# A change to a kernel

A Trainium2 kernel in raw Bass. Each change is traced through the code before it is run; then its result is given, and at the end why.

## The inputs

From the reference program:

~~~python
D_MODEL = 1024
BATCH = 1
SEQ = 1024
DEPTH = 1
SB_HEAD_DIM = 64
SB_WIDTH = D_MODEL // 4
SB_HEADS = SB_WIDTH // SB_HEAD_DIM
SB_BLOCK = 128
DN_HEAD_DIM = 128
DN_WIDTH = D_MODEL // 2
DN_HEADS = DN_WIDTH // DN_HEAD_DIM
DN_CONV = 4
DN_CHUNK = 64
HG_VAL_DIM = 64
HG_KEY_DIM = 64
HG_WIDTH = D_MODEL // 4
HG_HEADS = HG_WIDTH // HG_VAL_DIM
HG_KEY_WIDTH = HG_HEADS * HG_KEY_DIM
HG_CHUNK = 16
D_MIX = SB_WIDTH + DN_WIDTH + HG_WIDTH
SPLIT_SIZES = (SB_WIDTH, SB_WIDTH, SB_WIDTH,
               3 * DN_WIDTH, DN_WIDTH, DN_HEADS, DN_HEADS,
               HG_KEY_WIDTH, HG_KEY_WIDTH, HG_WIDTH, HG_WIDTH)
D_IN_PROJ = sum(SPLIT_SIZES)
D_FF = -(-8 * D_MODEL // (3 * 256)) * 256
EPS = 1e-6
kernel_name = "hybrid_sb_gdn_hgrn2_trunk"
_drawn_inputs = setup_inputs
def setup_inputs(seed: int = 0) -> dict:
    key = jax.random.key(seed)
    ks = jax.random.split(key, 20)
    f32 = jnp.float32
    def gain(k, shape):
        return 1.0 + 0.02 * jax.random.normal(k, shape, f32)
    dt = jnp.exp(jax.random.uniform(ks[6], (DEPTH, DN_HEADS), f32, math.log(1e-3), math.log(1e-1)))
    return {
        "x": jax.random.normal(ks[0], (BATCH, SEQ, D_MODEL), f32),
        "norm1": gain(ks[1], (DEPTH, D_MODEL)),
        "w_in": jax.random.normal(ks[2], (DEPTH, D_MODEL, D_IN_PROJ), f32) * D_MODEL ** -0.5,
        "sb_gain": gain(ks[3], (DEPTH, SB_HEAD_DIM)),
        "dn_conv": jax.random.normal(ks[4], (DEPTH, DN_CONV, 3 * DN_WIDTH), f32) * DN_CONV ** -0.5,
        "dn_a_log": jnp.log(jax.random.uniform(ks[5], (DEPTH, DN_HEADS), f32, 1.0, 16.0)),
        "dn_dt_bias": dt + jnp.log(-jnp.expm1(-dt)),
        "dn_gain": gain(ks[7], (DEPTH, DN_HEAD_DIM)),
        "hg_lb_logits": 0.1 * jax.random.normal(ks[8], (DEPTH, HG_KEY_WIDTH), f32),
        "hg_gain": gain(ks[9], (DEPTH, HG_VAL_DIM)),
        "w_out": jax.random.normal(ks[10], (DEPTH, D_MIX, D_MODEL), f32) * D_MIX ** -0.5,
        "norm2": gain(ks[11], (DEPTH, D_MODEL)),
        "w_gate": jax.random.normal(ks[12], (DEPTH, D_MODEL, D_FF), f32) * D_MODEL ** -0.5,
        "w_up": jax.random.normal(ks[13], (DEPTH, D_MODEL, D_FF), f32) * D_MODEL ** -0.5,
        "w_down": jax.random.normal(ks[14], (DEPTH, D_FF, D_MODEL), f32) * D_FF ** -0.5,
        "final_norm": gain(ks[15], (D_MODEL,)),
    }
def setup_inputs(seed=0):
    import zlib
    import numpy as np
    out = dict(_drawn_inputs(seed))
    spreads = {}
    factors = {'norm1': 3.024,
     'sb_gain': 5.097,
     'dn_gain': 7.365,
     'hg_gain': 8.0,
     'norm2': 4.456,
     'final_norm': 2.861}
    for name, (base, spread) in spreads.items():
        noise = np.random.default_rng([zlib.crc32(name.encode()), seed]).standard_normal(out[name].shape)
        drawn = base * np.exp(spread * noise) if base else spread * noise
        out[name] = __import__('jax').numpy.asarray(drawn.astype(out[name].dtype))
    for name, factor in factors.items():
        out[name] = (out[name] * factor).astype(out[name].dtype)
    return out
~~~

## The kernel

This version passes the check below. Parts that the changes do not touch are left out, as marked.

~~~python
import concourse.bass as bass
from concourse import mybir
from contextlib import ExitStack
F32 = mybir.dt.float32
F32R = mybir.dt.float32r
BF16 = mybir.dt.bfloat16
I32 = mybir.dt.int32
ALU = mybir.AluOpType
ACT = mybir.ActivationFunctionType
AX = mybir.AxisListType
ds = bass.ds
P = 128
HALF = 512
EPS = 1e-6
LEVELS = 7
def trunk_program(nc, a, out):
    T, D = a["x"].shape[1:]
    F = a["w_gate"].shape[2]
    NT, KT, NF = T // P, D // P, F // P
    SBH = 4
    SBD = a["sb_gain"].shape[1]
    DNH = a["dn_a_log"].shape[1]
    HGD = a["hg_gain"].shape[1]
    SBW, DNW, HGW = SBH * SBD, DNH * P, D // 4
    NC = 3 * DNW // P
    C_DN = 3 * SBW
    C_Z = C_DN + 3 * DNW
    C_AB = C_Z + DNW
    C_HQ = C_AB + 2 * DNH
    C_HF, C_HI, C_HG = C_HQ + HGW, C_HQ + 2 * HGW, C_HQ + 3 * HGW
    def tile_of(kind, j, first, per_pass, at):
        return kind, first + j * P, per_pass * P, at + j * P
    Z_AT, G_AT, I_AT = 2 * DNW, 3 * DNW, 3 * DNW + HGW
    Q_AT, K_AT, HQ_AT, HF_AT, HK_AT = 0, DNH, 2 * DNH, 2 * DNH + 2, 2 * DNH + 4
# ... lines 35 to 41 stand in the diff
    W_FF = W_OUT + 2 * KT
    SB_AT = 3 * DNW + 2 * HGW
    TM = SB_AT + SBW
    UNITS = []
    for hp in range(2):
        for q in range(NT):
            for at in range(0, (q + 1) * P, HALF):
                for hh in range(2):
                    UNITS.append((hp, q, hh, at, min((q + 1) * P - at, HALF)))
    assert len(UNITS) == NH
    KINDS = [SLOTS[k // 2 % NS][0] for k in range(NH)]
    CONV = [kind == "conv" for kind in KINDS]
    GATED = [kind in ("conv", "swish", "swish_chan") for kind in KINDS]
    BY_DVE = [kind in ("swish", "swish_chan") for kind in KINDS]
    CHANNEL = [(NC // 2) * (k // 2 // NS) + (SLOTS[k // 2 % NS][1] - C_DN) // P if CONV[k] else -1 for k in range(NH)]
    IS_Q = [0 <= ch < DNH for ch in CHANNEL]
    IS_K = [DNH <= ch < 2 * DNH for ch in CHANNEL]
    IS_F = [kind == "chan" for kind in KINDS]
    TURNED = [kind in ("conv", "swish", "plain", "gate") for kind in KINDS]
    TOKM = [t and not q for t, q in zip(TURNED, IS_Q)]
    WHOLE = [not t for t in TURNED]
    ENDS = [hh == 1 and at + n == (q + 1) * P for hp, q, hh, at, n in UNITS]
    def before(items, k):
        return sum(1 for u in items[:max(k, 0)] if u)
    ntok, nend = before(TOKM, NH), before(ENDS, NH)
    tm_dram = nc.dram_tensor("projected_tm", [T, TM], F32, kind="Internal").ap()
    cm_dram = nc.dram_tensor("projected_cm", [HK_AT + 2, P, T], F32, kind="Internal").ap()
    gc_dram = nc.dram_tensor("decay_rows", [NT * DNH, P], F32, kind="Internal").ap()
# ... lines 70 to 76 left out
    with ExitStack() as ctx:
        sems = {}
# ... lines 79 to 82 left out
        act_h = sb("act_h", [P, KT, T], F32R)
        act_l = sb("act_l", [P, KT, T], F32R)
        w_h = sb("w_h", [P, 2, KT, P], F32R)
        w_l = sb("w_l", [P, 2, KT, P], F32R)
        with nc.sbuf_tensor("ff_wide", [P, 4, T], F32) as ff_wide:
            pass
        ff_h = sb("ff_h", [P, 2, T], F32R)
        ff_l = sb("ff_l", [P, 2, T], F32R)
# ... lines 91 to 115 left out
        AREA = 25600
        with nc.sbuf_tensor("below", [P, 10 * D], F32), nc.sbuf_tensor("turns", [P, 3, 2, 4, HALF], F32R) as turns:
            pass
# ... lines 119 to 124 stand in the diff
                    n *= s
                v = area[:, at[0]:at[0] + n]
                at[0] += n
                assert at[0] <= AREA, (at[0] / 256)
                if len(shape) == 2:
                    v = v.rearrange("p (a b) -> p a b", b=shape[1])
# ... lines 131 to 143 stand in the diff
            v = carve(2 * 4, HALF).rearrange("p (z k) c -> p z k c", z=2)
            return turns[:, n, 0], turns[:, n, 1], v[:, 1], v
        T2, T3, T4 = (high_low(n) for n in range(3))
        w_diff = carve(4, P)
        raw_2 = carve(2 * KT, P).rearrange("p (f k) c -> p f k c", f=2)
        tmp_2 = carve(HALF)
        tmp_0, tmp_1 = gain_row[:, 0:HALF], gain_row[:, HALF:]
        xn_2 = ff_wide[:, 0:2, :]
        junk_2 = T4[3][:, :, :, T - P - HALF:].rearrange("p z k c -> p (z k) c")
        T1 = (act_h[:, 0:4, HALF:], act_l[:, 0:4, HALF:], ff_wide[:, 2:4, :].rearrange("p f (k c) -> p (f k) c", c=HALF))
        lo_cols, hi_cols = slice(0, HALF), slice(HALF, T)
        MOVING = {"p1": (act_h[:, 0:4, lo_cols], act_l[:, 0:4, lo_cols]), "p2": (act_h[:, 4:8, lo_cols], act_l[:, 4:8, lo_cols]),
                  "p3": (act_h[:, 4:8, hi_cols], act_l[:, 4:8, hi_cols]), "p4": T4[0:2], "p5": T1[0:2], "p6": T2[0:2], "p7": T3[0:2]}
        last_h, last_l = (v.rearrange("p k c -> p (k c)").rearrange("p (f c) -> p f c", c=T) for v in T2[0:2])
# ... lines 158 to 164 stand in the diff
        keep, take, att, wt = (carve(2, HALF) for _ in range(4))
        rem = carve(2, T + 1)
        cv = carve(2, HALF)
        cs = carve(2, HALF)
        cact = carve(2, HALF)
        tm_stage = carve(2, 4, P)
        ab_t = cv[:, :, :].rearrange("p a b -> p (a b)")
        cw_rows = carve(P)
# ... lines 173 to 195 stand in the diff
        gate = carve(DNW + HGW)
        mix = carve(D)
        junk_dn = carve(DNH, P)
        junk_hg = carve(4, 64)
        banks = [ctx.enter_context(nc.psum_tensor(f"banks{i}", [P, 2, HALF], F32)) for i in range(4)]
# ... lines 201 to 206 left out
        for name in ("z_done", "keep_ready", "take_ready", "left_ready", "a_ready", "a_turned", "wt_ready", "av_done", "o_evac",
                     "mix_evac0", "mix_evac1", "conv_step", "conv_done", "sg_ready", "act_ready",
                     "tm_turned", "tm_ready", "tm_stored0", "tm_stored1", "cm_stored", "act_stored0", "act_stored1", "hk_stored0", "hk_stored1",
# ... lines 210 to 213 left out
        for name in """rows_loaded gains_loaded o_stored0 o_stored1 gr_loaded pa_loaded pb_loaded kt_loaded0 kt_loaded1 qt_loaded hin_loaded0 hin_loaded1
                gc_stored zeroed decay_dve decay_act decay_sums pre_act pre_dve
                x_done t_turned t_whole d_done ks_done qs_done h_p vn_done mt_done o_done su_done kdt_done hs_done kk_done kq_done ho_done m_turned
                f_ln hg_sq hg_r t_copied kdt vn act_high eb kde h_el dn_sq dn_r egr span
                r xy tt hs_new f_log h_b h_sc e_sub e_cut act_low s_new h_qe m at0 dn_t fin_dn fin_hg fin_sb
                qd at vb gated h_dl t_init qb kdc h_ke kd
# ... lines 220 to 232 left out
        def split_high(e, w, b, used=True):
            e.wait_ge(sems[f"w_loaded{b}"], 8 * (w - b) + 16)
            if used:
# ... lines 236 to 240 left out
        def dense_part(e, w, b, th, dst, first, last):
            if first == 0:
                e.wait_ge(sems["wl_ready"], w + 1)
            cols = slice(th * HALF, (th + 1) * HALF)
# ... lines 245 to 385 left out
        def first_act(e):
            for m, (w, th) in enumerate(FIRST_ORDER):
# ... lines 388 to 392 left out
                if w == W_AB:
                    e.activation(ab_t[0:8, th * HALF:(th + 1) * HALF], first_bank(m)[0:8, :], ACT.Copy).then_inc(sems["dense_evac"], 1)
# ... lines 395 to 467 left out
        def before_mixer_act(e):
            e.wait_ge(sems["q_sq"], before(IS_Q, NH))
            e.wait_ge(sems["k_sq"], before(IS_K, NH))
# ... lines 471 to 477 left out
        def before_mixer_dve(e):
            e.wait_ge(sems["q_sq"], before(IS_Q, NH))
            e.wait_ge(sems["decay_act"], 7)
            e.wait_ge(sems["pre_act"], 5)
            e.tensor_scalar(eps_q[:, :, :], ssq_qk[:, 0], EPS, P * EPS, ALU.add, ALU.mult).then_inc(sems["pre_dve"], 1)
            e.tensor_tensor(d_all[:, :, :], d_all[:, :, :], beta[:, :, :], ALU.mult).then_inc(sems["pre_dve"], 1)
            e.tensor_tensor(vbs[:, :, :], rk[:, :, :], beta[:, :, :], ALU.mult).then_inc(sems["pre_dve"], 1)
            e.wait_ge(sems["pre_dve"], 2)
            e.scalar_tensor_tensor(out=neg_d[:, :, :], in0=d_all[:, :, :], scalar=-1.0, in1=eg[:, :, :],
                                   op0=ALU.mult, op1=ALU.mult).then_inc(sems["pre_dve"], 1)
            e.wait_ge(sems["pre_dve"], 4)
# ... lines 489 to 498 left out
        def mix_free(e, k, th):
            last = k - 2 + th if k == NH else k - 2
            if last < 0:
                e.wait_ge(sems["dense_evac"], 2 * W_P1 - 1 + th)
            elif BY_DVE[last]:
                e.wait_ge(sems["act_ready"], before(GATED, last + 1))
            else:
                own = sum(1 for n in range(last % 2, last + 1, 2) if not BY_DVE[n])
                e.wait_ge(sems[f"mix_evac{last % 2}"], own)
        def mix_taken(e, k):
            e.wait_ge(sems[f"mix_evac{k % 2}"], sum(1 for n in range(k % 2, k + 1, 2) if not BY_DVE[n]))
# ... lines 510 to 515 stand in the diff
                reach(e, "act_ready", before(GATED, k + 1))
                e.dma_start(cm_dram[at, :, (k % 2) * HALF:(k % 2 + 1) * HALF], cact[:, k % 2, :]).then_inc(sems[f"act_stored{k % 2}"], 16)
            def store_forget(k):
                mix_taken(e, k)
                e.dma_start(cm_dram[HK_AT + k // 2 // NS, :, (k % 2) * HALF:(k % 2 + 1) * HALF], cs[:, k % 2, :]).then_inc(sems[f"hk_stored{k % 2}"], 16)
            def store_chan(k):
                s = k // 2
                i, at = s // NS, SLOTS[s % NS][3]
                if GATED[k]:
                    reach(e, "act_ready", before(GATED, k + 1))
# ... lines 526 to 528 left out
                e.dma_start(cm_dram[at + i:at + i + 1, :, :].rearrange("a p t -> p (a t)"),
                            raw[:, s % 2, 3:3 + T]).then_inc(sems["cm_stored"], 16)
            def store_tok(k):
                i, (kind, col, per, at) = k // 2 // NS, SLOTS[k // 2 % NS]
                at = (CHANNEL[k] - DNH) * P if kind == "conv" else per * i + at
                reach(e, "tm_ready", before(TOKM, k + 1))
                e.dma_start(tm_dram[(k % 2) * HALF:(k % 2 + 1) * HALF, at:at + P]
                            .rearrange("(j p) c -> p j c", p=P), tm_stage[:, k % 2]).then_inc(sems[f"tm_stored{k % 2}"], 16)
# ... lines 537 to 539 left out
                reach(e, "o_evac", u + 1)
                e.dma_start(tm_dram[q * P:(q + 1) * P, SB_AT + hp * P:SB_AT + (hp + 1) * P],
                            o_stage[:, u % 2]).then_inc(sems[f"o_stored{u % 2}"], 16)
# ... lines 543 to 548 stand in the diff
                    store_forget(k - 2)
                if 2 <= k < NH + 2 and WHOLE[k - 2] and k % 2 == 1:
                    store_chan(k - 2)
                if 4 <= k < NH + 4 and TOKM[k - 4]:
# ... lines 553 to 557 left out
        def mix_pe(e):
            e.wait_ge(sems["small_ready"], 6)
            e.wait_ge(sems["decay_dve"], 8)
            def scores(k):
                reach(e, "take_ready", k)
# ... lines 563 to 571 left out
                mm.then_inc(sems["z_done"], 1)
            def turn_weights(k):
# ... lines 574 to 578 left out
                mm.then_inc(sems["a_turned"], 1)
            def weigh(k):
# ... lines 581 to 590 left out
                mm.then_inc(sems["av_done"], 1)
            def turn(k):
                reach(e, "tm_ready", before(TOKM, k))
                reach(e, "q_sq", before(IS_Q, k))
                if GATED[k]:
                    reach(e, "act_ready", before(GATED, k + 1))
                    src = cact[:, k % 2, :]
                else:
                    mix_taken(e, k)
                    src = raw[:, k // 2 % 2, 3 + (k % 2) * HALF:3 + (k % 2 + 1) * HALF]
# ... lines 601 to 615 left out
        def mix_act(e):
# ... lines 617 to 637 left out
            def sticks(k):
                n = UNITS[k][4]
                reach(e, "z_done", k // 2 + 1)
# ... lines 641 to 643 left out
                e.activation(take[:, k % 2, 0:n], Z[k % 2][:, 0:n], ACT.Sigmoid, scale=SBD ** -0.5).then_inc(sems["take_ready"], 1)
            def weights(k):
                n = UNITS[k][4]
                reach(e, "a_turned", k + 1)
                reach(e, "av_done", k - 1)
                e.activation(wt[:, k % 2, 0:n], AT[k % 2][:, 0:n], ACT.Copy).then_inc(sems["wt_ready"], 1)
            def conv_gate(k):
                reach(e, "conv_done", before(CONV, k + 1))
                reach(e, "act_ready", before(GATED, k - 1))
                forgotten(k)
                e.activation(cs[:, k % 2, :], cv[:, k % 2, :], ACT.Sigmoid).then_inc(sems["sg_ready"], 1)
            def query_squares(k):
                reach(e, "tm_turned", before(TURNED, k + 1))
                reach(e, "q_sq", before(IS_Q, k))
# ... lines 658 to 661 left out
            def key_squares(k):
                reach(e, "tm_ready", before(TOKM, k + 1))
                reach(e, "q_sq", before(IS_Q, k))
                reach(e, "k_sq", before(IS_K, k))
# ... lines 666 to 678 left out
            for k in range(NH + 5):
# ... lines 680 to 687 left out
                if 1 <= k <= NH and CONV[k - 1]:
                    conv_gate(k - 1)
                if 3 <= k < NH + 3 and IS_Q[k - 3]:
                    query_squares(k - 3)
                if 4 <= k < NH + 4 and IS_K[k - 4]:
# ... lines 693 to 698 stand in the diff
                e.wait_ge(sems[f"tm_stored{half}"], 16 * (ntok // 2))
                e.wait_ge(sems[f"o_stored{half}"], 16 * (nend // 2))
                e.wait_ge(sems[f"act_stored{half}"], 16 * ((before(IS_Q, NH) + before(IS_K, NH)) // 2))
                e.wait_ge(sems[f"hk_stored{half}"], 16 * (before(IS_F, NH) // 2))
            e.wait_ge(sems["gc_stored"], 16)
            e.wait_ge(sems["q_sq"], before(IS_Q, NH))
            e.wait_ge(sems["k_sq"], before(IS_K, NH))
            e.wait_ge(sems["o_sq"], nend)
            e.wait_ge(sems["av_done"], NH)
        def mix_pool(e):
            def left_after(k):
                hp, q, hh, at, n = UNITS[k]
                reach(e, "left_ready", k + 1)
                reach(e, "take_ready", k + 1)
                reach(e, "a_turned", k - 1)
# ... lines 714 to 718 left out
        def mix_dve(e):
# ... lines 720 to 728 left out
            def convolve(k):
                s = k // 2
                n = before(CONV, k)
                ch = CHANNEL[k]
                at = (k % 2) * HALF
                mix_taken(e, k)
                reach(e, "sg_ready", before(GATED, k - 1))
                reach(e, "act_ready", before(GATED, k - 1))
                e.tensor_scalar(cv[:, k % 2], raw[:, s % 2, at + 3:at + 3 + HALF], cw[:, 3, ch:ch + 1], None, ALU.mult).then_inc(sems["conv_step"], 1)
                for tap in range(2, -1, -1):
                    e.wait_ge(sems["conv_step"], 3 * n + 3 - tap)
                    ins = e.scalar_tensor_tensor(out=cv[:, k % 2], in0=raw[:, s % 2, at + tap:at + tap + HALF],
                                                 scalar=cw[:, tap, ch:ch + 1], in1=cv[:, k % 2], op0=ALU.mult, op1=ALU.add)
                    ins.then_inc(sems["conv_step" if tap else "conv_done"], 1)
            def gated(k):
                s, kind = k // 2, KINDS[k]
                reach(e, "sg_ready", before(GATED, k + 1))
                dst = cact[:, k % 2, :]
                if kind == "swish_chan":
                    reach(e, "cm_stored", 16 * (before(WHOLE, 2 * (s - 1)) // 2))
                    reach(e, "tm_turned", before(TURNED, 2 * (s - 1)))
                    dst = raw[:, s % 2, 3 + (k % 2) * HALF:3 + (k % 2 + 1) * HALF]
                else:
                    reach(e, "tm_turned", before(TURNED, k - 1))
                    reach(e, f"act_stored{k % 2}", 16 * sum(1 for n in range(k % 2, k, 2) if IS_Q[n] or IS_K[n]))
# ... lines 754 to 796 left out
        def live(c, upto=NT):
            return 0 <= c < upto
        def mixer_sync(e):
            def load_decays(c):
                reach(e, "e_cut", c)
                reach(e, "egr", c)
                e.dma_start(gr[:, :, :], gc_dram[c * DNH:(c + 1) * DNH, :].partition_broadcast(P)).then_inc(sems["gr_loaded"], 16)
            def load_rows(c):
                reach(e, "vb", c)
                reach(e, "kd", c)
                e.dma_start(pa[:, :], tm_dram[c * P:(c + 1) * P, 0:2 * DNW]).then_inc(sems["pa_loaded"], 16)
            def load_rest(c):
# ... lines 809 to 812 left out
                e.dma_start(pb[:, :], tm_dram[c * P:(c + 1) * P, 2 * DNW:]).then_inc(sems["pb_loaded"], 16)
            def load_keys(c):
                reach(e, "ks_done", c - 1)
                reach(e, "kq_done", c - 1)
                e.dma_start(kT[:, c % 2], cm_dram[K_AT:K_AT + DNH, :, c * P:(c + 1) * P].rearrange("a p c -> p a c")).then_inc(sems[f"kt_loaded{c % 2}"], 16)
            def load_queries(c):
                reach(e, "kq_done", c)
                reach(e, "qd", c)
                e.dma_start(qT[:, :, :], cm_dram[Q_AT:Q_AT + DNH, :, c * P:(c + 1) * P].rearrange("a p c -> p a c")).then_inc(sems["qt_loaded"], 16)
            def load_channels(c):
                reach(e, "h_p", 4 * (c - 1))
                reach(e, "qb", c - 1)
                reach(e, "kdc", c - 1)
                reach(e, "f_log", c - 1)
                reach(e, "h_qe", NX * (c - 1))
                reach(e, "h_ke", NX * (c - 1))
                e.dma_start(hin[:, c % 2], cm_dram[HQ_AT:HQ_AT + 6, :, c * P:(c + 1) * P].rearrange("a p c -> p a c")).then_inc(sems[f"hin_loaded{c % 2}"], 16)
# ... lines 830 to 842 stand in the diff
                    load_channels(v)
        def mixer_pe(e):
            LOW, HIGH = slice(0, 64), slice(64, P)
            def pack(c, lv):
                e.wait_ge(sems["tt"], NX * c + lv)
                e.wait_ge(sems["m"], c + 1)
                for h in range(DNH):
                    if lv == LAST:
                        mm = e.matmul(bank(0)[LOW, 256 + h * 64:256 + (h + 1) * 64], mm_[HIGH, h, LOW], tb1[HIGH, c % 2, h, :], start=True, stop=True)
                        continue
                    for rows in (LOW, HIGH):
                        mm = e.matmul(bank(0)[rows, h * 32:(h + 1) * 32], mm_[rows, h, rows], right(tb1[rows, c % 2], 2 ** lv)[:, h], start=True, stop=True)
                mm.then_inc(sems["x_done"], 1)
            def turn(c, lv):
                e.wait_ge(sems["tt"], NX * c + lv + 1)
                reach(e, "t_copied", NU * c + lv)
                for h in range(DNH):
                    for rows in (LOW, HIGH):
                        mm = e.matmul(bank(1)[rows, h * 64:(h + 1) * 64], tb1[rows, c % 2, h, :], ident[rows, rows], start=True, stop=True)
# ... lines 862 to 872 left out
            def key_state(c):
# ... lines 874 to 876 left out
                for h in range(DNH):
                    mm = e.matmul(bank(4)[:, h * P:(h + 1) * P], kT[:, c % 2, h, :], state[:, h, :], start=True, stop=True)
                mm.then_inc(sems["ks_done"], 1)
            def query_state(c):
                e.wait_ge(sems["qd"], c + 1)
                reach(e, "s_new", c)
                reach(e, "fin_dn", c)
                for h in range(DNH):
                    mm = e.matmul(bank(5)[:, h * P:(h + 1) * P], qd[:, h, :], state[:, h, :], start=(h == 0), stop=False, skip_group_check=True)
                mm.then_inc(sems["qs_done"], 1)
            def scores(c, q):
# ... lines 888 to 907 left out
                mm.then_inc(sems["h_p"], 1)
# ... lines 909 to 927 left out
            def query_intra(c):
                e.wait_ge(sems["vn"], c + 1)
                e.wait_ge(sems["at"], c + 1)
                for h in range(DNH):
                    mm = e.matmul(bank(5)[:, h * P:(h + 1) * P], at[:, c % 2, h, :], vnew[:, h, :], start=False, stop=True, skip_group_check=True)
                mm.then_inc(sems["o_done"], 1)
            def state_update(c):
                e.wait_ge(sems["kd"], c + 1)
# ... lines 936 to 940 left out
            def turn_keys(c):
                e.wait_ge(sems["kdc"], c + 1)
# ... lines 943 to 946 left out
            def gated_state(c):
                e.wait_ge(sems["kdt"], c + 1)
# ... lines 949 to 959 left out
            def key_query(c):
                e.wait_ge(sems["qt_loaded"], 16 * (c + 1))
# ... lines 962 to 965 left out
            def gated_out(c):
                e.wait_ge(sems["qb"], c + 1)
# ... lines 968 to 970 left out
                if c < NT - 1:
                    e.wait_ge(sems["kdt"], c + 1)
# ... lines 973 to 988 left out
            def step(t):
# ... lines 990 to 1050 left out
                if t == NT - 1:
                    out_product(e, 1)
                if live(t):
# ... lines 1054 to 1061 stand in the diff
                e.activation(dst, src, func, **kw).then_inc(sems[name], 1)
            def softplus(c):
                e.wait_ge(sems[f"hin_loaded{c % 2}"], 16 * (c // 2 + 1))
                reach(e, "h_b", 2 * c)
                act(hls[:, :, :], hin[:, c % 2, 2:4, :], ACT.Abs, "f_ln")
                e.wait_ge(sems["f_ln"], 3 * c + 1)
                act(hls[:, :, :], hls[:, :, :], ACT.Exp, "f_ln", scale=-1.0)
                e.wait_ge(sems["f_ln"], 3 * c + 2)
                act(hls[:, :, :], hls[:, :, :], ACT.Ln, "f_ln", bias=1.0)
# ... lines 1071 to 1086 left out
            def whole_inverse(c):
                e.wait_ge(sems["tt"], NX * c + NX - 1)
                reach(e, "vn_done", c)
                e.activation(t_full[0:64, :, 0:64], tb1[0:64, c % 2], ACT.Copy)
                act(t_full[64:P, :, 64:P], tb1[64:P, c % 2], ACT.Copy, "t_whole")
            def keys_turned(c):
                e.wait_ge(sems["kdt_done"], c + 1)
                reach(e, "hs_done", c)
                act(kdt[:, :, :], groups(bank(7)[:, 0:2 * P]), ACT.Copy, "kdt")
            def new_values(c):
                e.wait_ge(sems["vn_done"], c + 1)
                reach(e, "o_done", c)
                reach(e, "su_done", c)
                act(vnew[:, :, :], heads(bank(4)), ACT.Copy, "vn")
# ... lines 1101 to 1103 left out
            def from_start(c):
                e.wait_ge(sems["h_b"], 2 * c + 2)
                reach(e, "hs_new", c - 1)
                reach(e, "qb", c - 1)
                act(eb[:, c % 2], hb[:, :, :], ACT.Exp, "eb")
            def to_end(c):
                reach(e, "kdt_done", c - 1)
                for g in range(2):
                    act(kdc[:, c % 2, g, :], hb[:, g, :], ACT.Exp, "kde", scale=-1.0, bias=hb[:, g, P - 1:P])
# ... lines 1113 to 1115 left out
            def squares(c):
                e.wait_ge(sems["o_done"], c + 1)
# ... lines 1118 to 1128 left out
            def decays(c):
                e.wait_ge(sems["gr_loaded"], 16 * (c + 1))
                reach(e, "qd", c)
                act(egr[:, :, :], gr[:, :, :], ACT.Exp, "egr")
                e.wait_ge(sems["e_cut"], c + 1)
                act(span[:, :, :], span[:, :, :], ACT.Exp, "span", scale=-1.0)
            def step(t):
# ... lines 1136 to 1173 left out
                    lengths(t)
                if live(v):
                    decays(v)
# ... lines 1177 to 1184 stand in the diff
                e.tensor_tensor(dst, x, y, op).then_inc(sems[name], 1)
            def residual(c):
                e.wait_ge(sems["ks_done"], c + 1)
                e.wait_ge(sems["vb"], c + 1)
                for h in range(DNH):
                    ins = e.scalar_tensor_tensor(out=vb[:, h, :], in0=bank(4)[:, h * P:(h + 1) * P], scalar=neg_d[:, c, h:h + 1],
                                                 in1=vb[:, h, :], op0=ALU.mult, op1=ALU.add)
# ... lines 1192 to 1208 left out
            def update(c, lv):
# ... lines 1210 to 1217 left out
                if lv == LAST:
                    reach(e, "vn_done", c)
                    e.tensor_scalar(t_full[0:64, :, 64:P], bank(0)[0:64, 0:DNH * 64].rearrange("p (h c) -> p h c", c=64), -1.0, None,
                                    ALU.mult).then_inc(sems["tt"], 1)
                    return
                dst = right(tb1[:, c % 2], s)
                tt(dst, dst, blocks(new, s), ALU.subtract, "tt")
            def gated_state(c):
                e.wait_ge(sems["hs_done"], c + 1)
                e.wait_ge(sems["ho_done"], c + 1)
                for g in range(2):
                    for hh in range(2):
                        rows = slice(hh * 64, hh * 64 + 64)
                        ins = e.scalar_tensor_tensor(out=hstate[rows, g, rows], in0=hstate[rows, g, rows],
                                                     scalar=eb[rows, c % 2, g, P - 1:P],
                                                     in1=bank(6)[rows, g * P + hh * 64:g * P + hh * 64 + 64], op0=ALU.mult, op1=ALU.add)
                ins.then_inc(sems["hs_new"], 1)
            def log_sigmoids(c):
                e.wait_ge(sems["f_ln"], 3 * c + 3)
                e.scalar_tensor_tensor(out=hls[:, :, :], in0=hin[:, c % 2, 2:4, :], scalar=0.0, in1=hls[:, :, :],
                                       op0=ALU.min, op1=ALU.subtract).then_inc(sems["f_log"], 1)
            def running(c):
# ... lines 1240 to 1243 left out
                for g in range(2):
                    e.tensor_tensor_scan(hb[:, g, :], ones[:, :], hls[:, g, :], 0.0, ALU.mult, ALU.add).then_inc(sems["h_b"], 1)
            def take(c, lv):
                e.wait_ge(sems["h_p"], 4 * c + lv // 2 + 1)
# ... lines 1248 to 1260 left out
            def apart(c):
                e.wait_ge(sems["gr_loaded"], 16 * (c + 1))
# ... lines 1263 to 1266 left out
                absolute_value(e, span[:, :, :], span[:, :, :]).then_inc(sems["e_cut"], 1)
# ... lines 1268 to 1282 left out
            def with_decay(c):
                e.wait_ge(sems["kk_done"], c + 1)
                e.wait_ge(sems["span"], c + 1)
# ... lines 1286 to 1290 left out
            def scores(c):
                e.wait_ge(sems["kq_done"], c + 1)
                e.wait_ge(sems["span"], c + 1)
# ... lines 1294 to 1319 left out
            def step(t):
# ... lines 1321 to 1382 left out
                    scores(v)
                    pack(v, 0)
                    update(v, 0)
# ... lines 1386 to 1399 stand in the diff
                e.tensor_tensor(dst, x, y, op).then_inc(sems[name], 1)
            def decayed_queries(c):
                e.wait_ge(sems["qt_loaded"], 16 * (c + 1))
                e.wait_ge(sems["egr"], c + 1)
                reach(e, "qs_done", c)
                tt(qd[:, :, :], qT[:, :, :], egr[:, :, :], ALU.mult, "qd")
# ... lines 1406 to 1408 left out
            def values(c):
                e.wait_ge(sems["pa_loaded"], 16 * (c + 1))
                reach(e, "vn_done", c)
                tt(vb[:, :, :], heads(pa[:, DNW:]), per_head(vbs, c), ALU.mult, "vb")
            def gates(c):
# ... lines 1414 to 1416 left out
                for at_, n in ((0, DNW), (DNW, HGW)):
                    src = pb[:, (Z_AT if at_ == 0 else G_AT) - 2 * DNW:]
                    ins = e.tensor_tensor(gate[:, at_:at_ + n], src[:, 0:n], gain_row[:, SBW + at_:SBW + at_ + n], ALU.mult)
                ins.then_inc(sems["gated"], 1)
            def spread(c, lv):
# ... lines 1422 to 1425 left out
                mid = left(hb[:, :, :], h)[:, :, :, h - 1:h].to_broadcast([P, 2, 64 // h, h])
                tt(right(el[:, lv], h), right(hb[:, :, :], h), mid, ALU.subtract, "h_dl")
                tt(left(el[:, lv], h), mid, left(hb[:, :, :], h), ALU.subtract, "h_dl")
            def unit(c):
                reach(e, "t_whole", c - 1)
                reach(e, "x_done", NU * (c - 1))
                tt(tb1[:, c % 2], ident_2[:, :].unsqueeze(1).to_broadcast([P, DNH, 64]),
                   ones[:, 0:64].unsqueeze(1).to_broadcast([P, DNH, 64]), ALU.mult, "t_init")
            def from_start(c):
                e.wait_ge(sems["eb"], c + 1)
                reach(e, "ho_done", c - 1)
                tt(qb[:, c % 2], hin[:, c % 2, 0:2, :], eb[:, c % 2], ALU.mult, "qb")
            def to_end(c):
                e.wait_ge(sems["kde"], 2 * c + 2)
                tt(kdc[:, c % 2], kdc[:, c % 2], hin[:, c % 2, 4:6, :], ALU.mult, "kdc")
            def keys(c, lv):
                e.wait_ge(sems["h_el"], 2 * c + (1 if lv < 3 else 2))
                reach(e, "h_p", 4 * (c - 1) + lv // 2 + 1)
                h = half_of(lv)
                tt(left(hqk[:, lv], h), left(hin[:, c % 2, 4:6, :], h), left(el[:, lv], h), ALU.mult, "h_ke")
            def decayed_keys(c):
                e.wait_ge(sems["pa_loaded"], 16 * (c + 1))
                reach(e, "su_done", c)
                tt(kd[:, :, :], heads(pa[:, 0:DNW]), per_head(rest, c), ALU.mult, "kd")
            def step(t):
# ... lines 1451 to 1469 left out
                    for lv in range(LEVELS):
                        keys(u, lv)
                if live(u, NT - 1):
# ... lines 1473 to 1480 stand in the diff
            return bank(i % 2 if i < 4 else 4 + i % 2)
        def out_tile(i):
            return w_out[:, :, i % KT * P:(i % KT + 1) * P]
# ... lines 1484 to 1514 left out
        def out_taken(e, i):
# ... lines 1516 to 1518 left out
            split_high(e, W_OUT + i + 2, (W_OUT + i) % 2, used=False)
# ... lines 1520 to 1613 left out
        def ff_sync(e):
# ... lines 1615 to 1627 left out
            e.dma_start(final_row, a["final_norm"].partition_broadcast(P)).then_inc(sems["gain_loaded"], 16)
        def ff_pe(e):
# ... lines 1630 to 1657 left out
            def product(s, i):
# ... lines 1659 to 1662 left out
                if i == 0:
                    if kind == "gate" and p > 1:
                        e.wait_ge(sems["silu"], silu_made(p - 1, 1))
                    else:
                        e.wait_ge(sems["ffv"], 1 if kind == "gate" else ff_gained(p - 1, 1 if p > 1 else 2))
# ... lines 1668 to 1717 left out
        def ff_act(e):
# ... lines 1719 to 1727 left out
            def ff_high(p, q):
# ... lines 1729 to 1734 left out
                e.activation(ff_part(ff_h, last_h, p, f, slice(th * HALF, (th + 1) * HALF)), gs_at(q), ACT.Copy).then_inc(sems["ff_high"], 1)
# ... lines 1736 to 1972 left out
        def last_act(e):
            for c in range(2 * NT):
# ... lines 1975 to 1978 left out
                e.activation(last_junk, x_sb[:, t, n * HALF:(n + 1) * HALF], ACT.Square, accum_out=dst[:, t:t + 1]).then_inc(sems["norm_ssq"], 1)
# ... lines 1980 to 1993 left out
        def _(e):
# ... lines 1995 to 1999 left out
            e.dma_start(dt_row[:, :], a["dn_dt_bias"][0].partition_broadcast(P)).then_inc(sems["rows_loaded"], 16)
            e.dma_start(rate_log[:, :], a["dn_a_log"][0].partition_broadcast(P)).then_inc(sems["rows_loaded"], 16)
            first_sync(e)
            e.wait_ge(sems["decay_dve"], 8)
            e.dma_start(gc_dram, gc_rows[:, :]).then_inc(sems["gc_stored"], 16)
            e.wait_ge(sems["norm_xn"], NT)
            for first, n, width, name in ((0, SBH, SBD, "sb_gain"), (SBW, DNH, P, "dn_gain"), (SBW + DNW, 4, HGD, "hg_gain")):
                for h in range(n):
# ... lines 2008 to 2014 stand in the diff
            e.wait_ge(sems["qs_done"], NT)
            e.wait_ge(sems["kd"], NT - 1)
            e.wait_ge(sems["h_qe"], NX * NT)
            e.wait_ge(sems["h_ke"], NX * NT)
            for n in range(NT // 2):
                e.dma_start(x_sb[:, 2 * n:2 * n + 2, :], x_rows[:, 2 * n:2 * n + 2, :]).then_inc(sems[f"x_loaded{n}"], 16)
            load_tile(e, W_OUT + 3, (W_OUT + 3) % 2, out_tile(3))
            e.wait_ge(sems["fin_sb"], NT)
            e.wait_ge(sems["gated"], NT)
            e.dma_start(gain_row[:, :], a["norm2"][0].partition_broadcast(P)).then_inc(sems["gain_loaded"], 16)
            out_sync(e)
# ... lines 2026 to 2032 left out
        def _(e):
            assert masks(e) == CONSTS
# ... lines 2035 to 2040 left out
        def _(e):
            e.dma_start(gain_row[:, :], a["norm1"][0].partition_broadcast(P)).then_inc(sems["gain_loaded"], 16)
# ... lines 2043 to 2056 left out
        def _(e):
# ... lines 2058 to 2066 left out
        def _(e):
# ... lines 2068 to 2088 left out
~~~

## The check

Each version is built for the chip and then run in the instruction-level simulator with its race detector on. The run must end, and the outputs must be finite and agree with the reference within bounds. A version can fail by a data race, a semaphore race, a deadlock, NaN or inf, wrong values, a read of memory that it has not written, or a refusal by the build. The simulator fills memory that was never written with NaN and refuses most reads of bytes that still belong to an earlier tile.

## Change 1, to the kernel above

~~~diff
--- before.py
+++ after.py
@@ -35,7 +35,7 @@
     dn = [tile_of("conv", j, C_DN, NC // 2, 0) for j in range(NC // 2)]
     zz = [tile_of("swish", j, C_Z, 2, Z_AT) for j in range(2)]
     SLOTS = [dn[0], zz[0], dn[1], tile_of("plain", 0, C_HI, 1, I_AT), dn[2], tile_of("swish_chan", 0, C_HQ, 1, HQ_AT),
-             dn[3], zz[1], dn[4], tile_of("gate", 0, C_HG, 1, G_AT), dn[5], tile_of("chan", 0, C_HF, 1, HF_AT)]
+             dn[3], tile_of("chan", 0, C_HF, 1, HF_AT), dn[4], tile_of("gate", 0, C_HG, 1, G_AT), dn[5], zz[1]]
     NS = len(SLOTS)
     NH = 4 * NS
     W_AB, W_P1, W_OUT = 0, 7, 7 + 2 * NS
@@ -119,6 +119,8 @@
         area = sb("area", [P, AREA])
         def carver():
             at = [0]
+            def used():
+                return at[0]
             def carve(*shape):
                 n = 1
                 for s in shape:
@@ -131,13 +133,13 @@
                 if len(shape) == 3:
                     v = v.rearrange("p (a b c) -> p a b c", b=shape[1], c=shape[2])
                 return v
-            return carve
-        carve = carver()
+            return carve, used
+        carve, used = carver()
         x_sb = carve(NT, D)
         x_t = carve(4, HALF)
         xn = carve(2, D)
         junk = carve(D)
-        carve = carver()
+        carve, used = carver()
         carve(NT, D)
         gs = carve(4, HALF)
         def high_low(n):
@@ -158,7 +160,7 @@
         final_row = gs[:, 0:2, :].rearrange("p a b -> p (a b)")
         out_sb = area[:, 8192 + 2048 + 4096:8192 + 2048 + 4096 + NT * D].rearrange("p (t d) -> p t d", d=D)
         last_junk = raw_2[:, 0, 0:4, :].rearrange("p k c -> p (k c)")
-        carve = carver()
+        carve, used = carver()
         sb_t = carve(6, T)
         v_tm = carve(NT, SBW)
         raw = carve(2, T + 3)
@@ -173,23 +175,23 @@
         cw = carve(4, NC)
         o_stage = carve(2, P)
         junk_q, junk_o = carve(4, P), carve(2, SBD)
-        carve = carver()
-        span, egr, gr, mm_, qT, t_full = (carve(DNH, P) for _ in range(6))
+        carve, used = carver()
+        span, egr, gr, mm_, qT = (carve(DNH, P) for _ in range(5))
+        kT = carve(2 * DNH, P).rearrange("p (z h) c -> p z h c", z=2)
         xy, xy_last, tb0 = carve(DNH, 32), carve(DNH, 64), carve(DNH, 64)
+        tb1 = carve(2 * DNH, 64).rearrange("p (z h) c -> p z h c", z=2)
+        at = carve(2 * DNH, P).rearrange("p (z h) c -> p z h c", z=2)
+        assert used() <= 6 * T
+        hin = carve(12, P).rearrange("p (z n) c -> p z n c", z=2)
+        pa = carve(2 * DNW)
+        hls, hb = (carve(2, P) for _ in range(2))
         el = carve(LEVELS * 2, P).rearrange("p (n g) c -> p n g c", g=2)
-        qd, vb = carve(DNH, P), carve(DNH, P)
-        kT = carve(2 * DNH, P).rearrange("p (z h) c -> p z h c", z=2)
-        pa = carve(2 * DNW)
-        tb1 = carve(2 * DNH, 64).rearrange("p (z h) c -> p z h c", z=2)
-        kd, state = carve(DNH, P), carve(DNH, P)
-        hls, hb, kdt = (carve(2, P) for _ in range(3))
-        kdc = carve(4, P).rearrange("p (z g) c -> p z g c", z=2)
-        at = carve(2 * DNH, P).rearrange("p (z h) c -> p z h c", z=2)
-        vnew = carve(DNH, P)
-        hin = carve(12, P).rearrange("p (z n) c -> p z n c", z=2)
         hqk = carve(LEVELS * 2, P).rearrange("p (n g) c -> p n g c", g=2)
+        eb, qb, kdc = (carve(4, P).rearrange("p (z g) c -> p z g c", z=2) for _ in range(3))
+        vb, qd, kd, t_full = (carve(DNH, P) for _ in range(4))
+        assert used() <= 6 * T + NT * SBW + 2 * (T + 3) + 8 * HALF + 2 * (T + 1)
+        state, vnew, kdt = carve(DNH, P), carve(DNH, P), carve(2, P)
         sc = carve(4, P).rearrange("p (z g) c -> p z g c", g=2)
-        eb, qb = (carve(4, P).rearrange("p (z g) c -> p z g c", z=2) for _ in range(2))
         hstate = carve(2, P)
         pb = carve(TM - 2 * DNW)
         hv = pb[:, I_AT - 2 * DNW:I_AT - 2 * DNW + HGW]
@@ -510,6 +512,13 @@
         def unit_of(k):
             hp, q, hh, at, n = UNITS[k]
             return hp * NT + q
+        def load_early(e):
+            e.wait_ge(sems["gc_stored"], 16)
+            e.wait_ge(sems["act_stored0"], 16 * ((before(IS_Q, NH) + before(IS_K, NH)) // 2))
+            e.wait_ge(sems["z_done"], NH // 2)
+            e.dma_start(gr[:, :, :], gc_dram[0:DNH, :].partition_broadcast(P)).then_inc(sems["gr_loaded"], 16)
+            e.dma_start(kT[:, 0], cm_dram[K_AT:K_AT + DNH, :, 0:P].rearrange("a p c -> p a c")).then_inc(sems["kt_loaded0"], 16)
+            e.dma_start(qT[:, :, :], cm_dram[Q_AT:Q_AT + DNH, :, 0:P].rearrange("a p c -> p a c")).then_inc(sems["qt_loaded"], 16)
         def lead_sync(e):
             def store_act(k):
                 at = (Q_AT if IS_Q[k] else K_AT - DNH) + CHANNEL[k]
@@ -543,6 +552,8 @@
             for w in range(W_P1, W_P1 + 3):
                 lead_tile(e, w)
             for k in range(NH + 5):
+                if k == NH:
+                    load_early(e)
                 if 2 <= k < NH + 2 and (IS_Q[k - 2] or IS_K[k - 2]):
                     store_act(k - 2)
                 if 2 <= k < NH + 2 and IS_F[k - 2]:
@@ -693,6 +704,17 @@
                     key_squares(k - 4)
                 if 4 <= k < NH + 4 and ENDS[k - 4]:
                     out_squares(k - 4)
+        def mostly_mixed(e):
+            e.wait_ge(sems["cm_stored"], 16 * 4)
+            for half in range(2):
+                e.wait_ge(sems[f"tm_stored{half}"], 16 * (before(TOKM, NH - 2) // 2))
+                e.wait_ge(sems[f"act_stored{half}"], 16 * ((before(IS_Q, NH) + before(IS_K, NH)) // 2))
+                e.wait_ge(sems[f"hk_stored{half}"], 16 * (before(IS_F, NH) // 2))
+            e.wait_ge(sems["gc_stored"], 16)
+            e.wait_ge(sems["z_done"], NH // 2)
+            e.wait_ge(sems["conv_done"], before(CONV, NH))
+            e.wait_ge(sems["a_turned"], NH)
+            e.wait_ge(sems["av_done"], NH)
         def mixed_to_dram(e):
             e.wait_ge(sems["cm_stored"], 16 * 4)
             for half in range(2):
@@ -830,13 +852,15 @@
             load_channels(0)
             for t in TIMES:
                 u, v = t + 1, t + 2
-                if live(v):
+                if live(v) and v > 0:
                     load_decays(v)
                 if live(u):
                     load_rows(u)
+                if t == 0:
+                    mixed_to_dram(e)
                 if live(t):
                     load_rest(t)
-                if live(v):
+                if live(v) and v > 0:
                     load_keys(v)
                     load_queries(v)
                 if live(v) and v > 0:
@@ -1054,8 +1078,14 @@
                     gated_out(t)
                 if live(v):
                     m_turn(v)
-            e.wait_ge(sems["zeroed"], 4)
+            e.wait_ge(sems["take_ready"], NH)
+            mix_free(e, NH, 1)
             for t in TIMES:
+                if t == -1:
+                    mix_free(e, NH, 0)
+                    e.wait_ge(sems["zeroed"], 1)
+                if t == 0:
+                    e.wait_ge(sems["zeroed"], 4)
                 step(t)
         def mixer_act(e):
             def act(dst, src, func, name, **kw):
@@ -1177,8 +1207,11 @@
                 if live(u):
                     inverse(u, 5)
                     whole_inverse(u)
-            e.wait_ge(sems["zeroed"], 4)
             for t in TIMES:
+                if t == -1:
+                    e.wait_ge(sems["zeroed"], 1)
+                if t == 0:
+                    e.wait_ge(sems["zeroed"], 4)
                 step(t)
         def mixer_dve(e):
             def tt(dst, x, y, op, name):
@@ -1386,14 +1419,14 @@
                 if live(t):
                     final_sb(t)
                     final_dn(t)
-            e.wait_ge(sems["zeroed"], 4)
             e.wait_ge(sems["gains_loaded"], 16 * (SBH + DNH + 4))
             for t in TIMES:
+                if t == -1:
+                    e.wait_ge(sems["zeroed"], 1)
+                if t == 0:
+                    e.wait_ge(sems["zeroed"], 4)
                 step(t)
         def mixer_pool(e):
-            mixed_to_dram(e)
-            for v in (sc[:, :, :, :], state[:, :, :], hstate[:, :, :], t_full[:, :, :]):
-                e.memset(v, 0.0).then_inc(sems["zeroed"], 1)
             e.wait_ge(sems["gains_loaded"], 16 * (SBH + DNH + 4))
             e.wait_ge(sems["decay_act"], 7)
             def tt(dst, x, y, op, name):
@@ -1473,8 +1506,17 @@
                     decayed_keys(u)
                 if t == NT - 1:
                     split_low(e, W_OUT + 1, (W_OUT + 1) % 2)
-            e.wait_ge(sems["pre_dve"], 4)
             for t in TIMES:
+                if t == -2:
+                    e.wait_ge(sems["z_done"], NH // 2)
+                if t == -1:
+                    mostly_mixed(e)
+                    e.memset(t_full[:, :, :], 0.0).then_inc(sems["zeroed"], 1)
+                    e.wait_ge(sems["pre_dve"], 4)
+                if t == 0:
+                    mixed_to_dram(e)
+                    for v in (sc[:, :, :, :], state[:, :, :], hstate[:, :, :]):
+                        e.memset(v, 0.0).then_inc(sems["zeroed"], 1)
                 step(t)
         NO = 2 * KT
         def out_bank(i):
@@ -2008,7 +2050,7 @@
                     at = first + h * width
                     e.dma_start(gain_row[:, at:at + width], a[name][0].partition_broadcast(P)).then_inc(sems["gains_loaded"], 16)
             lead_sync(e)
-            mixed_to_dram(e)
+            mostly_mixed(e)
             mixer_sync(e)
             load_tile(e, W_OUT + 2, W_OUT % 2, out_tile(2))
             e.wait_ge(sems["vn_done"], NT)
~~~

### Trace

1. Hunks, in order.
- `SLOTS`: the HF `chan` tile moves to slot 7, `zz[1]` to slot 11.
- `carver` also returns `used`; its call sites unpack two names.
- The mixer area is laid out again, with two asserts.
- `load_early` is new: it loads `gr`, `kT[:,0]`, `qT` at sync trip `k == NH`.
- `mostly_mixed` is new; sync uses it before `mixer_sync`.
- `mixer_sync` skips decays, keys and queries for v=0 and runs `mixed_to_dram` at t=0.
- PE, ACT and DVE split the wait on `zeroed`; PE gains `take_ready` and `mix_free` waits.
- Pool moves its memsets and waits into the loop.

2. Slot order. NS=12, NH=48. `chan` is k=14,15,38,39; `swish` is k=2,3,22,23,26,27,46,47. Columns and DRAM rows travel with each tuple, and both swapped slots are odd, so `raw` parity stays 1. CHANNEL for the conv slots is unchanged.

3. Does `raw[:,1]` reuse break? Slot 5 stores it whole, slot 7 now does too, and slot 9 writes it next. The printed form in `gated` is `before(WHOLE, 2*(s-1))//2`. For s=7 that gives 1 store, for s=9 it gives 2, which is right. The evacuation on ACT is in left-out lines. Slot 9 already followed a whole store in slot 5, so a count over WHOLE would adapt; the line itself is not visible.

4. Last trips. k=46,47 are now `BY_DVE`. `mix_free(e, NH, 0)` takes last=46 and waits `act_ready` for `before(GATED, 47)`; with th=1, last=47. Both counts are reached by the DVE's `gated` trips, which need nothing from the PE's mixer.

5. Old mix layout in floats: sb_t 0–6144, v_tm –8192, raw –10246, keep/take/att/wt –14342, rem –16392, cv –17416, cs –18440, cact –19464, tm_stage –20488, cw_rows –20616, cw –20664, o_stage –20920, junk –21560.

6. New mixer layout: span, egr, gr, mm_, qT to 2560; kT 3584; xy 3712; xy_last 3968; tb0 4224; tb1 4736; at 5760, and the first assert holds (6144). hin 7296; pa 8320; hls, hb 8832; el 10624; hqk 12416; eb, qb, kdc 13952; vb 14464; qd 14976; kd 15488; t_full 16000. The second bound is 6144+2048+2054+4096+2050 = 16392, which holds. state 16512; vnew 17024; kdt 17280; sc 17792; hstate 18048; pb (2304−1024=1280) 19328; gate 20096; mix 21120; junk 21888. That is below AREA 25600. Every rearrange has the right factor (12=2·6, 8=2·4, 4=2·2).

7. `load_early` writes 1024–1536, 2048–2560 and 2560–3072, all in sb_t. The late reader of sb_t is the score matmul. `z_done` rises once per pair (`reach z_done, k//2+1`), so 24 covers all scores. The DRAM source is tokens 0–127, stored by even k only. Q and K channels are 0–7, 16 trips, so `act_stored0` must reach 128, and it is waited for. The last such trip is k=27, long before trip 48. `gc_stored` covers gc_dram.

8. Can sync at trip 48 block its own producers? Left for sync are `store_tok(44..47)` and the last output store. Printed `turn(44)` needs `tm_ready` for trips before 44, and the stage reuse behind it needs stores already issued. Score pairs wait on `take_ready`, from ACT. No printed path from `z_done` leads to a store after trip 48.

9. Counts of `gr_loaded`, `kt_loaded0`, `qt_loaded`: one +16 each for c=0 early, and `live(v) and v > 0` drops the duplicate. v=1 at t=-1 waits `e_cut` 1, `egr` 1, `kq_done` 1, `qd` 1, all from chunk 0.

10. `mostly_mixed` and `tm_stored`. TOKM has 32 trips, 30 before k=46, so the wait is 240 of 256. Could the store of k=46 fill the count early? One DMA posts partial increments, so the question is real. `store_tok(46)` first waits `tm_ready`, whose writer reuses `tm_stage[:, 0]`; that reuse has to follow the previous store, although its line is left out. With it, store 15 has landed before store 16 starts.

11. Data read after `mostly_mixed`: `load_rows` reads columns 0–1023, keys and values, last stored at k=44,45. Only `zz[1]` of pass two is missing; it lies in pb's columns, and `load_rest(0)` follows `mixed_to_dram` on sync. Channel rows are covered by `cm_stored` 64 and full `hk_stored`.

12. Overwrites in the second region. hin crosses sb_t and v_tm: `z_done` and `av_done` cover them. pa crosses v_tm and raw[0], whose last readers are convolutions 44,45: `conv_done` is full. raw[1] was last turned at k=43, implied by the stores. hls, hb, el, hqk, eb and kdc derive from `hin_loaded`, so they follow sync's wait. keep, take, att, wt and rem feed `a_turned` and `av_done`, both 48. vb and kd wait `pa_loaded`. The swish tiles at 46,47 go to cact, not raw.

13. qd at 14464–14976 lies in rem. Could pool write it at t=-2? It waits `qs_done` c, and `load_queries(v)` waits `qd` for chunk u, which fits production at step u, first at t=-1. Pool's step lines are partly left out. Even at -2, the remaining exposure would depend on those lines.

14. Pool at t=-2: `unit` writes tb1, inside sb_t, after `z_done` 24. At t=-1 `mostly_mixed` precedes the t_full memset over rem, and `pre_dve` 4 precedes `values` and `decayed_keys`, readers of vbs and rest.

15. t_full: `whole_inverse(u)` on ACT and the LAST `update` on DVE start at t=-1, after `zeroed` 1, the t_full memset. The order of increments changed so that 1 means t_full. state and hstate hold the recurrence and are needed from t=0; PE, ACT and DVE wait 4 there.

16. sc is zeroed at t=0. If DVE's `take` wrote chunk 0's scores at t=-1, the memset would erase them. `take`'s call site is left out. sc holds four heads without parity, beside the one `gated_out(t)`, which fits production at step t.

17. kdt at 17024–17280 lies in cv. Its producer chain passes kdc on pool at t=-1 or later, hence stores through k=45, hence `gated(45)`, cv's last reader.

18. PSUM. The first PE products at t=-2 follow `take_ready` 48, freeing both Z banks, and `mix_free(NH,1)`. `m_turn` needs `m` from DVE, which needs `span` from ACT; both engines by then are past their mix evacuations. Bank numbers of key-key and key-query are left out. At t=-1 `mix_free(NH,0)` and pool's wait cover the rest.

19. Deadlock at t=0: pool and sync wait `mixed_to_dram`; every store it counts was issued in `lead_sync`. It closes.

20. Weighing: no printed line yields a fault. The riskiest new access is the early load into sb_t, closed by `e.wait_ge(sems["z_done"], NH // 2)`; next is sc's late memset, resting on an unseen call site. A pass is the forecast, with a race or wrong values there as the remaining risk.

Verdict before the run: it passes the check (chance of passing: 75 in 100).

### Result

The version failed with a data race.

~~~text
RaceCondition: Single-core race (core 0)
WRITE(area) without proper synchronization with prior op READ(area) which is PE instruction #3867, but this WRITE is only synchronized with PE instructions through #3850. The current op is SDMA packets on HWDGE queue of SP (qSPDynamicHW) engines 0,1,2,3,4,5,6,7,8,9,10,11,12,13,14,15 (#176 on engine 0).
Prior Instruction I-13290 :  PE Matmult wait:S[at]>=8 out=[dt.float32@banks2_set+512:[[1024, 128], [1, 128]]] in=[dt.float32@area_set+16512:[[25600, 128], [1, 128]], dt.float32@area_set+5248:[[25600, 128], [1, 128]]] start_tensor_calc=False stop_tensor_calc=True tile_size=(128, 128) tile_position=(0, 0) 
Current Instruction I-488 :  SP DMACopy out=[dt.float32@area_set+4096:[[25600, 128], [1024, 2], [1, 1024]]] in=[dt.float32@in_x_set+524288:[[1024, 128], [131072, 2], [1, 1024]]] queue=qSPDynamicHW mode=Copy oob_is_err=True cce_op=AluOpType.bypass single_packet=False ant_dge_precooked=True  update:S[x_loaded2]+=16
~~~

## Trying a fix

The prior read is PE matmult #3867, which waits `at` >= 8 and reads `vnew` (16512) and `at` (5248, parity 1): `query_intra(7)`. The write is the sync DMA with `x_loaded2`, covering `x_sb` floats 4096 to 6143. The changed layout puts `at` at 4736 to 5760; before, it lay beyond `x_sb`, which ends at 8192. Sync waits for `vn_done` and `qs_done`, but `query_intra(7)` comes after both and raises `o_done`, which sync never awaits. PE is therefore known only through #3850. The same move puts `tb1` (4224) and `hin` (5760 to 7296) under `x_sb`. A repair can wait for their last readers too: `t_whole`, and those `load_channels` names, `h_p`, `qb`, `kdc`, `f_log`. Waiting before the loads keeps the new layout and its early loads.

~~~diff
--- before.py
+++ after.py
@@ -2056,4 +2056,10 @@
             e.wait_ge(sems["vn_done"], NT)
             e.wait_ge(sems["qs_done"], NT)
+            e.wait_ge(sems["o_done"], NT)
+            e.wait_ge(sems["t_whole"], NT)
+            e.wait_ge(sems["f_log"], NT)
+            e.wait_ge(sems["h_p"], 4 * NT)
+            e.wait_ge(sems["qb"], NT)
+            e.wait_ge(sems["kdc"], NT - 1)
             e.wait_ge(sems["kd"], NT - 1)
             e.wait_ge(sems["h_qe"], NX * NT)
~~~

`o_done` at 8 orders `query_intra(7)` before the `x_sb` loads, and the other waits cover `tb1` and `hin`. The counts follow the printed waits: one per chunk, four for `h_p`, and `NT - 1` for `kdc`, whose last chunk likely needs no state update. Nothing in the mixer reads `x_sb`. The risks are an unseen reader of `hin`, a deadlock through the later weight tile, and a further hidden race; a pass is likelier. Chance of passing: 77 in 100.

The patched version passed the check.

The run confirms that the patched waits remove the reported race; nothing was run on a chip. `o_done` cures it, but all four loads wait, though `at` (4736 to 5760) meets only the load with n = 2, so for the reported race the other three need no such wait. No run tested the other added waits alone. For `tb1`, the last `pack` on PE is also a reader. The wait on `o_done` covers it, provided that this `pack` stands before `query_intra(7)` in PE's order, which is in left-out lines. The `NT - 1` count for `kdc` and "Nothing in the mixer reads `x_sb`" rest on left-out lines. So does "which sync never awaits": the message shows only that no wait covering this matmul precedes this load.

## Why change 1 failed

The rule comes from the message: a DMA issued from SP may overwrite bytes of `area` only after waits that cover every earlier compute reader of those bytes. Before the change the addresses protected these lines: `at` lay at 11392 to 12416, above the end of `x_sb` at 8192.

A chip could be harmed too: the Trainium skill's overview says engines synchronise only through semaphores, so attention weights could be replaced by `x` (not run).

The trace in hindsight. Step 6 computed the end of `at`, 5760, but no step compared the new layout with what reuses the area after the mixer. Steps 7 and 12 looked only backwards, at old buffers such as `sb_t`, `v_tm`, `raw` and `rem`. The printed `x_sb = carve(NT, D)` and the loop over `x_sb[:, 2 * n:2 * n + 2, :]` were there to compare.

Step 7 has a wrong number: K channels 6 and 7 come from slots 0 and 2 of the second pass, k = 24, 25, 28 and 29, so the last such trip is 29, not 27. Its conclusion about the stores stands.

Step 3 tests the `cm_stored` formula at s=7 and s=9, but in `gated` it runs only for `swish_chan`, at s=5 and s=17, giving 0 and 2 stores.

Step 11 says that only `zz[1]` of pass two is missing after `mostly_mixed`, but that function also leaves out `o_stored0` and `o_stored1`, so the output columns from `SB_AT` are not covered either. They too lie in `pb`'s columns, and `load_rest(0)` follows `mixed_to_dram`, so the conclusion stands.

Step 19 says that every store counted by `mixed_to_dram` was issued in `lead_sync`, but the store behind `gc_stored` is issued on sync before `lead_sync` is called. It is issued earlier still, so the conclusion stands.

Step 20's claim that no printed line yields a fault is false, since the printed waits and reload show this one. The late `sc` memset that step 16 feared is unchanged in the patched version, which passed.

To carry over. When a change moves buffers inside a hand-carved area, compare each new range with the next phase's tiles as well as the previous phase's, and check that the waits before each reload cover, directly or through other waits, every reader of whatever now lies there.
